# A change to a kernel

A Trainium2 kernel in raw Bass. Each change is traced through the code before it is run; then its result is given, and at the end why.

## The inputs

From the reference program:

~~~python
D_MODEL = 1024
BATCH = 1
SEQ = 256
DEPTH = 2
DEC_BATCH = 1
DEC_SEQ = 1024
PAST_LEN = 128
HEAD_DIM = 64
D_MIX = D_MODEL
D_DIL = 3 * D_MIX // 8
D_NA = D_MIX // 4
D_CONV = D_MIX - D_DIL - D_NA
N_DIL_HEADS = D_DIL // HEAD_DIM
N_NA_HEADS = D_NA // HEAD_DIM
D_IN = 3 * D_MIX
CONV_WIDTH = 3
DIL_BRANCHES = ((128, 1), (512, 4), (2048, 16))
DIL_BLOCK = 128
GRID_W = 64
NA_ROWS = 8
NA_COLS = 16
NA_COL_BLOCK = 16
NA_KEY_COLS = 32
ROPE_THETA = 10000.0
D_FF = -(-8 * D_MODEL // (3 * 256)) * 256
RMS_EPS = 1e-6
kernel_name = 'hybrid_bidir_conv_dilated_natten_encoder'
_drawn_inputs = setup_inputs
def setup_inputs(seed: int = 0) -> dict:
    key = jax.random.key(seed)
    ks = jax.random.split(key, 14)
    nrm = lambda k, shape, scale: jax.random.normal(k, shape, jnp.float32) * scale
    gain = lambda k: 1.0 + 0.05 * jax.random.normal(k, (DEPTH, D_MODEL), jnp.float32)
    return {
        'x_prompt': nrm(ks[0], (BATCH, SEQ, D_MODEL), 1.0),
        'x_sample': nrm(ks[1], (DEC_BATCH, DEC_SEQ, D_MODEL), 1.0),
        'g_pre_mix': gain(ks[2]),
        'w_in': nrm(ks[3], (DEPTH, D_MODEL, D_IN), D_MODEL ** -0.5),
        'conv_w': nrm(ks[4], (DEPTH, CONV_WIDTH, D_CONV), CONV_WIDTH ** -0.5),
        'rpb': nrm(ks[5], (DEPTH, N_NA_HEADS, 2 * NA_ROWS - 1, 2 * NA_COLS - 1), 0.2),
        'w_out': nrm(ks[6], (DEPTH, D_MIX, D_MODEL), D_MIX ** -0.5),
        'g_post_mix': gain(ks[7]),
        'g_pre_ffn': gain(ks[8]),
        'w_gate': nrm(ks[9], (DEPTH, D_MODEL, D_FF), D_MODEL ** -0.5),
        'w_up': nrm(ks[10], (DEPTH, D_MODEL, D_FF), D_MODEL ** -0.5),
        'w_down': nrm(ks[11], (DEPTH, D_FF, D_MODEL), D_FF ** -0.5),
        'g_post_ffn': gain(ks[12]),
    }
def setup_inputs(seed=0):
    import zlib
    import numpy as np
    out = dict(_drawn_inputs(seed))
    spreads = {}
    factors = {}
    for name, (base, spread) in spreads.items():
        noise = np.random.default_rng([zlib.crc32(name.encode()), seed]).standard_normal(out[name].shape)
        drawn = base * np.exp(spread * noise) if base else spread * noise
        out[name] = __import__('jax').numpy.asarray(drawn.astype(out[name].dtype))
    for name, factor in factors.items():
        out[name] = (out[name] * factor).astype(out[name].dtype)
    return out
~~~

## The kernel

This version passes the check below. Parts that the changes do not touch are left out, as marked.

~~~python
from contextlib import ExitStack
import numpy as np
import concourse.bass as bass
from concourse import mybir
F32 = mybir.dt.float32
F32R = mybir.dt.float32r
ALU = mybir.AluOpType
ACT = mybir.ActivationFunctionType
P = 128
DEPTH = 2
D = 1024
KT = D // P
S_SAMPLE, S_PROMPT = 1024, 256
T = S_SAMPLE + S_PROMPT
CHUNKS = ((0, 512), (512, 512), (1024, 256))
NCH = len(CHUNKS)
# ... lines 17 to 19 left out
D_IN = 3 * D
# ... lines 21 to 46 left out
SUM_BANK = 7
# ... lines 48 to 59 left out
class Numbered(dict):
    def __init__(self, keys):
        super().__init__()
        for key in keys:
            assert key not in self, key
            self[key] = len(self) + 1
        self.made = 0
    def step(self, key):
        self.made += 1
        assert self[key] == self.made, (key, self[key], self.made)
        return 1
# ... lines 71 to 80 left out
for L in range(DEPTH):
# ... lines 82 to 97 left out
SPLIT = Numbered(WEIGHTS)
# ... lines 99 to 109 left out
def gate_up(L, s, c=None):
# ... lines 111 to 116 left out
def last_stage(L):
    first = first_block(L + 1) if L + 1 < DEPTH else []
# ... lines 119 to 121 left out
def groups():
    order = first_block(0)
    for L in range(DEPTH):
# ... lines 125 to 136 left out
GROUP = Numbered(groups())
# ... lines 138 to 142 left out
YO_DONE = Numbered(OUT)
ACC_DONE = Numbered(DN)
FC = [(L, f, c) for L, kind, f, c in GU if kind == "u"]
GATES = [(L, f, c) for L, kind, f, c in GU if kind == "g"]
GATE, SIG, SGR = Numbered(GATES), Numbered(GATES), Numbered(GATES)
HID, HID_HI, HID_LO = Numbered(FC), Numbered(FC), Numbered(FC)
def drains():
    order = []
    for L in range(DEPTH):
# ... lines 152 to 156 left out
DRAIN = Numbered(drains())
ROPED = [g for g in DRAIN if g[1] in "kq" and g[2] in DIL]
SWAP, SINE, ROPE = Numbered(ROPED), Numbered(ROPED), Numbered(ROPED)
def splits():
    order = []
    for L in range(DEPTH):
# ... lines 163 to 167 left out
    return order
STACK_HI, STACK_LO = Numbered(splits()), Numbered(splits())
EVENTS = [(-1, "x", c) for c in range(NCH)]
for L in range(DEPTH):
    for ph in range(2):
        e = 2 * L + ph
        if e < 2 * DEPTH - 1:
            order = ("y0", "y1", "x0", "y2", "x1", "x2") if ph else ("y0", "x0", "y1", "y2", "x1", "x2")
# ... lines 176 to 182 stand in the diff
    return same[at - 1] if at else None
def between(first, second):
    order = []
    for item, n in first:
        order.append(item)
        for _ in range(n):
            order.append(second.pop(0))
    return order + second
# ... lines 191 to 194 left out
def squares():
    order = sum((eight(-1, "x", c) for c in range(NCH)), [])
    for L in range(DEPTH):
# ... lines 198 to 203 left out
        if L + 1 < DEPTH:
# ... lines 205 to 208 left out
SQUARE = Numbered(squares())
ON_VECTOR = [(2 * L + 1, "x", 0) for L in range(DEPTH - 1)]
ADD = Numbered([q for q in SQUARE if q[3] and q[:3] not in ON_VECTOR])
ADD_V = Numbered([q for q in SQUARE if q[3] and q[:3] in ON_VECTOR])
Z_STEPS = [q for q in SQUARE if q[1] == "x" and q[0] >= 0]
Z_LAST = [(2 * DEPTH - 1, "x", c, k) for c in range(NCH) for k in range(KT)]
Z_HALF = Numbered(Z_STEPS + Z_LAST)
Z = Numbered(Z_STEPS + Z_LAST)
XHI = Numbered([q for q in SQUARE if q[1] == "x"])
XLO = Numbered([q for q in SQUARE if q[1] == "x"])
TP_BASE = [0]
for nb in range(DEPTH * BLOCKS):
    TP_BASE.append(TP_BASE[-1] + quad_starts(units_of(nb % BLOCKS))[-1])
MIXED = Numbered([(L, c, n) for L in range(DEPTH) for c in range(NCH) for n in range(len(MIXED_PIECES))])
# ... lines 223 to 239 left out
def build(nc, xt, w_in, w_out, w_gate, w_up, w_down, gains, conv_w, rpb, tables, small, mixed,
          parked, out):
    with ExitStack() as ctx:
        at = [SCRATCH]
        def place(name, shape, dt=F32, offset=None):
            size = int(np.prod(shape[1:])) * 4
            if offset is None:
                offset, at[0] = at[0], at[0] + (size + 31) // 32 * 32
            assert offset + size <= TOP, (name, offset + size)
            return nc.alloc_sbuf_tensor_at(name, shape, dt, offset=offset)
        XH = [place(f"XH{c}", [P, KT, n], F32R) for c, (t0, n) in enumerate(CHUNKS)]
        x_at = at[0]
        XL = [place(f"XL{c}", [P, KT, n], F32R) for c, (t0, n) in enumerate(CHUNKS)]
        X = [place(f"X{c}", [P, KT, n], offset=x_at + KT * t0 * 4) for c, (t0, n) in enumerate(CHUNKS)]
        RS = place("RS", [P, T])
        w_at = at[0]
        at[0] += 5 * 8192
        EYE = place("EYE", [P, 2 * P + GRID_W])
# ... lines 258 to 264 stand in the diff
                [base + o for o in (91136, 57344, 65536, 73728, 32768)]
        WH = [place(f"WH{s}", [P, KT, P], F32R, offset=o) for s, o in enumerate(slots)]
        WL = [place(f"WL{s}", [P, KT, P], F32R, offset=o + 4096) for s, o in enumerate(slots)]
        RAW = [place(f"RAW{s}", [P, KT, P], offset=o + 4096) for s, o in enumerate(slots)]
        QS = [place(f"QS{h}", [P, T], F32R, offset=base + 5120 * h) for h in range(2)]
        KH = [place(f"KH{h}", [P, T], F32R, offset=base + 10240 + 5120 * h) for h in range(2)]
        KL = [place(f"KL{h}", [P, T], F32R, offset=base + 20480 + 5120 * h) for h in range(2)]
        V = place("V", [P, TILES, 2, P], F32R, offset=base + 30720)
        PR = place("PR", [P, 2, 1024], offset=base + 40960)
        pt = (w_at + 4 * 8192, base + 49152)
        PTH = [place(f"PTH{i}", [P, 2, 4, P], F32R, offset=o) for i, o in enumerate(pt)]
        PTL = [place(f"PTL{i}", [P, 2, 4, P], F32R, offset=o + 4096) for i, o in enumerate(pt)]
        TA = place("TA", [P, T + 4], offset=base + 57344)
        TB = place("TB", [P, T + 4], offset=base + 62496)
        TC = place("TC", [P, T + 4], offset=base + 67648)
        YB = place("YB", [P, T], offset=base + 72800)
        TAB = place("TAB", [P, 2 * T + 1920], offset=base + 77920)
        COS, SIN, LOG = TAB[:, 0:T], TAB[:, T:2 * T], TAB[:, 2 * T:]
        EB = place("EB", [P, 2, 14, GRID_W], offset=base + 77920)
        IB = place("IB", [P, 2, 10, GRID_W], offset=base + 85088)
        STAT = place("STAT", [P, 16], offset=base + 95840)
        NM, SM, RC, CW = STAT[:, 0:4], STAT[:, 4:8], STAT[:, 8:12], STAT[:, 12:15]
        OT = place("OT", [P, 2, HD], offset=base + 95904)
        YN = place("YN", [P, 2, P], offset=base + 96416)
        YO = [place(f"YO{c}", [P, KT, CHUNKS[c][1]], offset=base + o)
              for c, o in enumerate((0, 16384, 82944))]
        ACC = [place(f"ACC{c}", [P, KT, n], offset=base + KT * t0 * 4) for c, (t0, n) in enumerate(CHUNKS)]
        SQ = {k: place(f"SQ{k}", [P, 2, 512], offset=base + o) for k, o in (("y", 40960), ("x", 45056))}
        SS2 = place("SS2", [P, 256], offset=base + 81920)
        SS = {k: place(f"SS{k}", [P, 512], offset=base + o) for k, o in (("y", 49152), ("x", 51200))}
        RT = [place(f"RT{i}", [P, 512], offset=base + 53248 + 2048 * i) for i in range(2)]
        HH = [place(f"HH{t}", [P, T], F32R, offset=base + 57344 + 5120 * t) for t in range(2)]
        HL = [place(f"HL{t}", [P, T], F32R, offset=base + 67584 + 5120 * t) for t in range(2)]
        HF = [place(f"HF{t}", [P, T], offset=base + 67584 + 5120 * t) for t in range(2)]
        SG = place("SG", [P, T], offset=base + 77824)
        PS = ctx.enter_context(nc.psum_tensor("PS", [P, 8, 512], F32))
        def sem(name):
            return ctx.enter_context(nc.semaphore(name))
# ... lines 303 to 338 left out
        s_recip = sem("recip")
# ... lines 340 to 352 left out
        s_sig = sem("sig")
        s_sgr = sem("sgr")
        s_h = sem("h")
        s_hh = sem("hh")
        s_hl = sem("hl")
        s_acc = sem("acc")
        s_sq = sem("sq")
# ... lines 360 to 366 stand in the diff
        s_zh = sem("zh")
        s_z = sem("z")
        s_xh = sem("xh")
        s_xl = sem("xl")
        def final(unit):
            L, kind, i = unit
            return GROUP[(L, "d", i // 2, 2, KT - 1)] if kind == "d" else GROUP[unit + (2,)]
# ... lines 374 to 387 left out
        def span(c):
            return slice(CHUNKS[c][0], CHUNKS[c][0] + CHUNKS[c][1])
        block = ctx.enter_context(nc.Block())
        @block.sync
        def _(sp):
# ... lines 393 to 408 left out
            def chunk_of(flat, c):
                t0, n = CHUNKS[c]
# ... lines 411 to 421 left out
            def store(e, c):
                sp.wait_ge(s_z, Z[e, "x", c, KT - 1])
                dst = chunk_of(out if e == 2 * DEPTH - 1 else parked[e % 2], c)
# ... lines 425 to 430 left out
            def biases(L, j):
                sp.wait_ge(s_masked, NU * (BLOCKS * L + 3 + j))
                for half in range(2):
                    rows = slice(1, 15) if half == 0 else slice(0, 14)
                    for h in range(2):
                        sp.dma_start(EB[64 * half:64 * half + 64, h, :, :], rpb[L, 2 * j + h, :, rows, :]) \
# ... lines 437 to 451 left out
            for L in range(DEPTH):
# ... lines 453 to 470 left out
                for c, (t0, n) in enumerate(CHUNKS):
# ... lines 472 to 505 left out
                if L + 1 < DEPTH:
# ... lines 507 to 522 left out
            for c in range(NCH):
                sp.wait_ge(s_zst[c], 16 * 2 * DEPTH)
        @block.gpsimd
        def _(pool):
# ... lines 527 to 530 left out
                                        ALU.subtract).then_inc(s_lo, 1)
            def add(e, kind, c, k):
                if k == 0:
                    return
                n = CHUNKS[c][1]
                pool.wait_ge(s_sq, SQUARE[e, kind, c, k])
                if k > 1:
                    pool.wait_ge(s_add, ADD[e, kind, c, k - 1])
# ... lines 539 to 544 stand in the diff
                    .then_inc(s_sgr, SGR.step((L, f, c)))
            def gate_conv(L, j):
                for t0, n, o in CONV_PARTS:
                    pool.wait_ge(s_drained, DRAIN[L, "h", j, 2])
                    pool.wait_ge(s_edge, 3 * (3 * L + j + 1))
                    nc.gpsimd.tensor_tensor(TC[:, o:o + n], TA[:, t0:t0 + n], TB[:, t0:t0 + n],
                                            ALU.mult).then_inc(s_gated, 1)
            def convolved(L, j):
                for t0, n, o in CONV_PARTS:
                    pool.wait_ge(s_drained, DRAIN[L, "b", j, 2])
                    pool.wait_ge(s_tap, 3 * (3 * L + j + 1))
                    nc.gpsimd.tensor_tensor(TB[:, t0:t0 + n], TB[:, t0:t0 + n],
                                            TA[:, o - 1:o - 1 + n], ALU.mult).then_inc(s_convolved, 1)
            def mixed_low(L, c, m):
                b0, b1 = MIXED_PIECES[m]
                pool.wait_ge(s_mhi, MIXED[L, c, m])
                nc.gpsimd.tensor_tensor(XL[c][:, b0:b1, :], X[c][:, b0:b1, :],
                                        XH[c][:, b0:b1, :].bitcast(F32), ALU.subtract) \
# ... lines 563 to 571 stand in the diff
                for b in DIL:
                    if b:
                        low((L, "h", b))
                    low((L, "b", b))
                    low((L, "k", b + 1))
                    low((L, "q", b + 1))
                    gate_conv(L, b)
                    low((L, "v", b + 1))
# ... lines 580 to 585 left out
                for c, unit in ((0, 4), (1, 5), (2, None)):
                    for m in range(4):
                        mixed_low(L, c, m)
                    if unit:
                        low((L, "o", unit))
                low((L, "o", 6))
                low((L, "o", 7))
                e = 2 * L
# ... lines 594 to 599 stand in the diff
                            new += 1
                        if c == 1 and i == 7:
                            low((L, "g", 0))
# ... lines 603 to 618 stand in the diff
                        low((L, "u", f))
                    for c in range(NCH):
                        scaled_gate(L, 2 * s, c)
                    low((L, "d", 2 * s))
                    low((L, "d", 2 * s + 1))
                    for c in range(NCH):
                        scaled_gate(L, 2 * s + 1, c)
                f = 2 * END
                e = 2 * L + 1
                for i in (f, f + 1):
                    low((L, "g", i))
                    low((L, "u", i))
                scaled_gate(L, f, 0)
                scaled_gate(L, f + 1, 0)
                low((L, "d", f))
                low((L, "d", f + 1))
# ... lines 635 to 658 stand in the diff
                s = SLOT[unit]
                act.wait_ge(s_load[s], LOADED[unit])
                nc.scalar.activation(WH[s][:, :, :], RAW[s][:, :, :], ACT.Copy) \
                    .then_inc(s_hi, SPLIT.step(unit))
            def square(src, e, kind, c, k):
                n = CHUNKS[c][1]
                if k == 0:
                    before = earlier((e, kind, c))
                    if sums(e, kind, c) is SS2:
                        act.wait_ge(*added(KT - 1, e, kind, c - 1))
                    elif before:
                        act.wait_ge(s_sumd, SUMMED[before])
                    dst = sums(e, kind, c)[:, 0:n]
                else:
                    if k >= 3:
# ... lines 674 to 684 stand in the diff
                if kind == "y" and c == 2:
                    act.wait_ge(s_z, Z[e, "x", 0, KT - 1])
                dst = RT[c % 2][:, 0:n] if kind == "y" else RS[:, span(c)]
                nc.scalar.activation(dst, PS[:, SUM_BANK, 0:n], ACT.Copy) \
                    .then_inc(s_rstd, RSTD.step((e, kind, c)))
            def new_high(e, c, k):
                act.wait_ge(s_z, Z[e, "x", c, k])
                nc.scalar.activation(XH[c][:, k, :], stream(e)[c][:, k, :], ACT.Copy, scale=next_gain(e, k)) \
                    .then_inc(s_xh, XHI.step((e, "x", c, k)))
            def square_new(e, c, k):
                square(stream(e)[c][:, k, :], e, "x", c, k)
            def first_high(c, k):
                act.wait_ge(s_xin[k // 2 if c == 0 else 3 + c], 16)
                nc.scalar.activation(XH[c][:, k, :], ACC[c][:, k, :], ACT.Copy,
                                     scale=next_gain(-1, k)).then_inc(s_xh, XHI.step((-1, "x", c, k)))
            def swap(L, part, b, c):
# ... lines 701 to 703 left out
                ps = PS[:, bank_of(L, part, b, c), 0:CHUNKS[c][1]]
# ... lines 705 to 713 left out
            def split_k(L, b, c):
# ... lines 715 to 719 left out
                for h in range(2):
                    own = TB[64 * h:64 * h + 64, span(c)]
                    for half in (h, 1 - h):
                        ins = nc.scalar.activation(KH[h][64 * half:64 * half + 64, span(c)], own, ACT.Copy)
# ... lines 724 to 729 left out
            def split_v(nb, parts):
                for g in parts:
                    bank, a, n = VBANKS[g]
                    act.wait_ge(s_vt, 3 * nb + g + 1)
                    ps = PS[:, bank, 0:n * P].rearrange("p (t h d) -> p t h d", h=2, d=HD)
                    nc.scalar.activation(V[:, a:a + n, :, 0:HD], ps, ACT.Copy).then_inc(s_vh, 1)
            def attention(L, b, beside):
# ... lines 737 to 739 left out
                def exp(u):
                    i, h, k0, nkt = units[u]
                    act.wait_ge(s_masked, first + u + 1)
                    nc.scalar.activation(PR[:, u % 2, 0:nkt * P], PR[:, u % 2, 0:nkt * P], ACT.Exp,
                                         scale=-1.0, bias=NM[:, u % 4:u % 4 + 1],
                                         accum_out=SM[:, u % 4:u % 4 + 1]).then_inc(s_exped, 1)
                def o_low(u):
# ... lines 747 to 750 left out
                    nc.scalar.activation(OT[:, u % 2, :], PS[:, banks[u % 2], HD:P],
                                         ACT.Copy, scale=RC[:, u % 4:u % 4 + 1]).then_inc(s_o_tmp, 1)
                def y_block(i):
                    act.wait_ge(s_yt, TILES * nb + i + 1)
                    ps = PS[:, banks[1], 0:P]
                    if b == LAST:
                        c = min(i // 4, 2)
                        at = i * P - CHUNKS[c][0]
# ... lines 759 to 764 left out
                for u in range(NU + 2):
                    if u < NU:
                        for g, (a, n) in enumerate(quads(units[u][3])):
# ... lines 768 to 770 left out
                            nc.scalar.activation(
                                PTH[u % 2][:, g, 0:n, :].rearrange("p t q -> p (t q)"),
                                PS[:, 4 + g, 0:n * P], ACT.Copy).then_inc(s_pth, 1)
# ... lines 774 to 791 left out
            def out_drain(L, c, i):
                e, n = 2 * L, CHUNKS[c][1]
                ps = PS[:, OUT_BANK(c, i), 0:n]
# ... lines 795 to 801 left out
            def hidden_high(L, f, c):
                act.wait_ge(s_h, HID[L, f, c])
                nc.scalar.activation(HH[f % 2][:, span(c)], HF[f % 2][:, span(c)], ACT.Copy) \
                    .then_inc(s_hh, HID_HI.step((L, f, c)))
# ... lines 806 to 810 left out
            high((0, "k", 0))
            for k in range(KT):
                first_high(0, k)
                if k in (3, 5):
                    high((0, "q" if k == 3 else "v", 0))
            for c in (1, 2):
                for k in range(KT):
                    first_high(c, k)
# ... lines 819 to 827 stand in the diff
            high((0, "h", 0))
            for L in range(DEPTH):
                e = 2 * L - 1
# ... lines 831 to 837 stand in the diff
                split_k(L, 0, 0)
                split_q(L, 0, 0)
                swap(L, "k", 0, 2)
                swap(L, "q", 0, 2)
                for c in (1, 2):
                    split_k(L, 0, c)
                    split_q(L, 0, c)
# ... lines 845 to 884 left out
                    if b != LAST:
                        store_block(L, b)
                high((L, "o", 6))
                high((L, "o", 7))
                e = 2 * L
                for c in range(NCH):
                    new = squared = 0
# ... lines 892 to 898 stand in the diff
                            new += 1
                        for _ in range(SQUARE_PACE[i] if c == 1 else 0):
                            square_new(e, 0, squared)
                            squared += 1
# ... lines 903 to 916 stand in the diff
                    square_new(e, 1, k)
# ... lines 918 to 933 stand in the diff
                    silu(L, f, 2)
                    hidden_high(L, f, 2)
                for s in range(1, END):
                    for f in (2 * s, 2 * s + 1):
                        high((L, "g", f))
                        high((L, "u", f))
                    for f in (2 * s, 2 * s + 1):
# ... lines 941 to 945 left out
                        for c in range(NCH):
                            hidden_high(L, f, c)
                f = 2 * END
                e = 2 * L + 1
                more_layers = L + 1 < DEPTH
# ... lines 951 to 953 left out
                silu(L, f, 0)
                hidden_high(L, f, 0)
                silu(L, f + 1, 0)
                high((L, "d", f))
                high((L, "d", f + 1))
                hidden_high(L, f + 1, 0)
                silu(L, f, 1)
# ... lines 961 to 967 stand in the diff
                silu(L, f + 1, 1)
                for k in range(2, 3) if more_layers else ():
                    new_high(e, 0, k)
                hidden_high(L, f + 1, 1)
                silu(L, f, 2)
                for k in range(KT):
                    square_acc(L, 1, k)
                    if more_layers and k in (1, 3, 5):
                        new_high(e, 0, 3 + k // 2)
                if more_layers:
# ... lines 978 to 984 stand in the diff
                hidden_high(L, f + 1, 2)
                if more_layers:
                    for k in range(KT):
# ... lines 988 to 994 stand in the diff
                    for k in range(4):
                        square_acc(L, 2, k)
                    new_high(e, 1, 4)
                    for k in range(4, KT):
# ... lines 999 to 1025 stand in the diff
                if k > 1:
                    dve.wait_ge(s_addv, ADD_V[e, kind, c, k - 1])
                nc.vector.tensor_tensor(SS[kind][:, 0:n], SS[kind][:, 0:n], SQ[kind][:, k % 2, 0:n],
                                        ALU.add).then_inc(s_addv, ADD_V.step((e, kind, c, k)))
            def step(e, c, k):
                Y = stream(e)[c]
                if k == 0:
                    dve.wait_ge(s_rstd, RSTD[e, "y", c])
                    dve.wait_ge(s_res[c], 16 * (e + 1))
                    if e % 2 == 0:
                        dve.wait_ge(s_yo, YO_DONE[e // 2, "o", KT - 1, c])
                if k < KT:
                    key, z = (e, "x", c, k), Y[:, k, :]
                    nc.vector.scalar_tensor_tensor(z, z, post_gain(e, k), RT[c % 2][:, 0:CHUNKS[c][1]],
                                                   ALU.mult, ALU.mult).then_inc(s_zh, Z_HALF.step(key))
                    dve.wait_ge(s_zh, Z_HALF[key])
                    nc.vector.tensor_tensor(z, z, X[c][:, k, :], ALU.add).then_inc(s_z, Z.step(key))
                if k and e < 2 * DEPTH - 1:
                    key = (e, "x", c, k - 1)
                    dve.wait_ge(s_xh, XHI[key])
                    nc.vector.scalar_tensor_tensor(XL[c][:, k - 1, :], Y[:, k - 1, :], next_gain(e, k - 1),
                                                   XH[c][:, k - 1, :].bitcast(F32), ALU.mult,
                                                   ALU.subtract).then_inc(s_xl, XLO.step(key))
# ... lines 1049 to 1055 left out
            def norm_tables(L, c):
                if c == 0:
                    dve.wait_ge(s_tab, 16 * (L + 1))
                dve.wait_ge(s_rstd, RSTD[2 * L - 1, "x", c])
# ... lines 1060 to 1062 left out
            def drain(L, part, b, c):
# ... lines 1064 to 1079 left out
                ps = PS[:, bank_of(*key), 0:CHUNKS[c][1]]
# ... lines 1081 to 1086 left out
            def rope(L, part, b, c):
# ... lines 1088 to 1099 left out
                nc.vector.tensor_tensor(Z, Z, turned, ALU.add).then_inc(s_rope, ROPE.step(key))
            def low_k(L, b, c):
                dve.wait_ge(s_stack_hi, STACK_HI[L, "k", b, c])
                for h in range(2):
                    own = slice(64 * h, 64 * h + 64)
                    for half in (h, 1 - h):
                        ins = nc.vector.tensor_tensor(KL[h][64 * half:64 * half + 64, span(c)],
# ... lines 1107 to 1116 left out
            def split_v(nb):
                for g, (bank, a, n) in enumerate(VBANKS):
                    dve.wait_ge(s_vh, 3 * nb + g + 1)
                    ps = PS[:, bank, 0:n * P].rearrange("p (t h d) -> p t h d", h=2, d=HD)
                    nc.vector.tensor_tensor(V[:, a:a + n, :, HD:P], ps, V[:, a:a + n, :, 0:HD].bitcast(F32),
                                            ALU.subtract).then_inc(s_vl, 1)
            def attention(L, b, table, beside=None):
# ... lines 1124 to 1126 left out
                def mask(u):
# ... lines 1128 to 1132 left out
                    ps = PS[:, 2 * (u % 2):2 * (u % 2) + 2, :].rearrange("p b n -> p (b n)")
                    nc.vector.tensor_tensor_reduce(PR[:, u % 2, 0:nkt * P], ps[:, 0:nkt * P],
                                                   table(i, h, nkt), -1.0, 3e38, ALU.add, ALU.min,
                                                   NM[:, u % 4:u % 4 + 1]).then_inc(s_masked, 1)
                def normalise(u):
# ... lines 1138 to 1141 left out
                    nc.vector.scalar_tensor_tensor(YN[:, i % 2, h * HD:h * HD + HD],
                                                   PS[:, banks[u % 2], 0:HD],
                                                   RC[:, u % 4:u % 4 + 1], OT[:, u % 2, :],
                                                   ALU.mult, ALU.add).then_inc(s_y, 1)
                def y_low(i):
                    c = min(i // 4, 2)
                    at = i * P - CHUNKS[c][0]
                    dve.wait_ge(s_yb, TILES * nb + i + 1)
                    nc.vector.tensor_tensor(XL[c][:, LAST, at:at + P], PS[:, banks[1], 0:P],
# ... lines 1151 to 1155 left out
                for u in range(NU + 2):
                    if beside is not None:
                        beside(u)
                    if u < NU:
                        for g, (a, n) in enumerate(quads(units[u][3])):
                            dve.wait_ge(s_pth, tp + starts[u] + g + 1)
                            high = PTH[u % 2][:, g, 0:n, :].rearrange("p t q -> p (t q)")
                            nc.vector.tensor_tensor(
                                PTL[u % 2][:, g, 0:n, :].rearrange("p t q -> p (t q)"),
                                PS[:, 4 + g, 0:n * P], high.bitcast(F32), ALU.subtract) \
# ... lines 1166 to 1168 left out
                    if u < NU:
                        dve.wait_ge(s_exped, first + u + 1)
                        nc.vector.reciprocal(RC[:, u % 4:u % 4 + 1], SM[:, u % 4:u % 4 + 1]) \
# ... lines 1172 to 1185 left out
            def gate(L, f, c):
                dve.wait_ge(s_group, GROUP[L, "g", f, c])
                nc.vector.tensor_tensor(SG[:, span(c)], PS[:, bank_of(L, "g", f, c), 0:CHUNKS[c][1]],
                                        RS[:, span(c)], ALU.mult).then_inc(s_gate, GATE.step((L, f, c)))
            def hidden(L, f, c):
                dve.wait_ge(s_group, GROUP[L, "u", f, c])
                dve.wait_ge(s_sgr, SGR[L, f, c])
                nc.vector.tensor_tensor(HF[f % 2][:, span(c)], PS[:, bank_of(L, "u", f, c), 0:CHUNKS[c][1]],
# ... lines 1194 to 1198 left out
            def accumulate(L, s, c, k):
# ... lines 1200 to 1202 left out
                dve.wait_ge(s_group, GROUP[key])
                ps = PS[:, bank_of(*key), 0:CHUNKS[c][1]]
                if s == 0:
                    ins = nc.vector.tensor_copy(ACC[c][:, k, :], ps)
                else:
                    ins = nc.vector.tensor_tensor(ACC[c][:, k, :], ACC[c][:, k, :], ps, ALU.add)
                ins.then_inc(s_acc, ACC_DONE.step(key))
            nc.vector.memset(EPSC[:, :], EPS).then_inc(s_eps, 1)
# ... lines 1211 to 1217 stand in the diff
                    if c == 2:
                        low_k(L, 0, 0)
                        low_q(L, 0, 0)
                    norm_tables(L, c)
# ... lines 1222 to 1229 stand in the diff
                    low_k(L, 0, c)
                    low_q(L, 0, c)
                for b in range(BLOCKS):
                    if b and b in DIL:
                        drain(L, "k", b, 0)
                        rope(L, "k", b, 0)
                        drain(L, "k", b, 1)
                        rope(L, "k", b, 1)
# ... lines 1238 to 1254 left out
                    if b in DIL:
                        for c in range(NCH):
                            drain(L, "c", b, c)
                        def convolution(u):
# ... lines 1259 to 1269 left out
                            if u in (11, 13):
                                tap = {11: 0, 13: 2}[u]
                                dve.wait_ge(s_tap, 3 * (3 * L + b) + (1 if tap == 0 else 2))
                                nc.vector.scalar_tensor_tensor(TA[:, 0:T + 1], TC[:, tap:tap + T + 1],
                                                               CW[:, tap:tap + 1], TA[:, 0:T + 1],
                                                               ALU.mult, ALU.add).then_inc(s_tap, 1)
# ... lines 1276 to 1278 left out
                    else:
# ... lines 1280 to 1296 left out
                        nc.vector.tensor_tensor(e3, e3, cmask.unsqueeze(1).to_broadcast([P, 28, GRID_W]),
                                                ALU.add).then_inc(s_biased, 1)
                        dve.wait_ge(s_biased, done + 1)
                        nc.vector.tensor_copy(IB[:, :, :, :], EB[:, :, 2:12, :]).then_inc(s_biased, 1)
                        dve.wait_ge(s_biased, done + 2)
                        nc.vector.memset(IB[0:64, :, 8:10, :], MASKED).then_inc(s_biased, 1)
                        nc.vector.memset(IB[64:128, :, 0:1, :], MASKED).then_inc(s_biased, 1)
                        nc.vector.memset(IB[64:128, :, 9:10, :], MASKED).then_inc(s_biased, 1)
# ... lines 1305 to 1331 stand in the diff
                    gate(L, f, 2)
                    hidden(L, f, 2)
                for c in range(NCH):
                    for k in range(KT):
                        accumulate(L, 0, c, k)
                for s in range(1, END):
                    for f in (2 * s, 2 * s + 1):
# ... lines 1339 to 1346 left out
                e = 2 * L + 1
                more_layers = L + 1 < DEPTH
                gate(L, f, 0)
                hidden(L, f, 0)
                gate(L, f + 1, 0)
                hidden(L, f + 1, 0)
                gate(L, f, 1)
# ... lines 1354 to 1360 stand in the diff
                step(e, 0, 2)
                hidden(L, f + 1, 1)
                gate(L, f, 2)
                for k in range(KT):
                    accumulate(L, END, 1, k)
                    if k in (1, 3, 5):
# ... lines 1367 to 1373 stand in the diff
                if more_layers:
                    for k in range(1, KT):
# ... lines 1376 to 1383 stand in the diff
                    for k in range(4, KT):
                        accumulate(L, END, 2, k)
                    for k in range(5, KT + 1):
                        step(e, 1, k)
                else:
                    for k in range(4):
                        step(e, 1, k)
                    for k in range(KT):
# ... lines 1392 to 1401 stand in the diff
                    dve.wait_ge(s_rstd, RSTD[e, "x", 0])
        @block.tensor
        def _(pe):
            def products(out, wh, wl, xh, xl, first, last):
                nc.tensor.matmul(out, wh, xh, start=first, stop=False)
                nc.tensor.matmul(out, wh, xl, start=False, stop=False)
                return nc.tensor.matmul(out, wl, xh, start=False, stop=last)
            def tiles(key, ts, order=tuple(range(KT))):
                c, s = key[3], SLOT[key[:3]]
                out = PS[:, bank_of(*key), 0:CHUNKS[c][1]]
# ... lines 1412 to 1427 left out
            def sum_squares(e, kind, c):
                pe.wait_ge(*added(KT - 1, e, kind, c))
                if SUMMED[e, kind, c] > 1:
                    pe.wait_ge(s_rstd, SUMMED[e, kind, c] - 1)
                for j in range(CHUNKS[c][1] // P):
                    last = nc.tensor.matmul(PS[:, SUM_BANK, j:j + 1], sums(e, kind, c)[:, j * P:(j + 1) * P],
                                            ones[:, 0:1], start=True, stop=True)
                last.then_inc(s_sumd, SUMMED.step((e, kind, c)))
            def spread(e, kind, c):
                pe.wait_ge(s_inverted, INVERTED[e, kind, c])
                for j in range(CHUNKS[c][1] // P):
                    last = nc.tensor.transpose(PS[:, SUM_BANK, j * P:(j + 1) * P],
                                               RI[:, j:j + 1].to_broadcast([P, P]), ident)
                last.then_inc(s_spread, SPREAD.step((e, kind, c)))
# ... lines 1442 to 1478 left out
            def turn_v(nb):
                for g, (bank, a, n) in enumerate(VBANKS):
                    if g == 2:
                        pe.wait_ge(s_vl, 3 * nb + 1)
                    for j in range(n):
                        t = a + j
                        last = nc.tensor.transpose(PS[:, bank, j * P:(j + 1) * P],
                                                   YB[:, t * P:(t + 1) * P], ident)
                    last.then_inc(s_vt, 1)
            def attention(L, b, beside=None):
# ... lines 1489 to 1491 left out
                def scores(u):
# ... lines 1493 to 1496 left out
                    for a, n in quads(nkt):
                        keys = slice((k0 + a) * P, (k0 + a + n) * P)
                        bank = PS[:, 2 * (u % 2) + a // 4, 0:n * P]
# ... lines 1500 to 1502 left out
                def turn(u):
# ... lines 1504 to 1507 left out
                    for g, (a, n) in enumerate(quads(nkt)):
                        for j in range(n):
                            last = nc.tensor.transpose(
                                PS[:, 4 + g, j * P:(j + 1) * P],
                                PR[:, u % 2, (a + j) * P:(a + j + 1) * P], ident)
                        last.then_inc(s_tp, 1)
                def values(u):
# ... lines 1515 to 1523 left out
                    o = PS[:, banks[u % 2], 0:P]
# ... lines 1525 to 1532 left out
                def turn_y(i):
                    pe.wait_ge(s_y, first + 2 * i + 2)
                    nc.tensor.transpose(PS[:, banks[1], 0:P], YN[:, i % 2, :], ident).then_inc(s_yt, 1)
# ... lines 1536 to 1584 left out
            def down_groups(L, s, c, event=None):
                t0, n = CHUNKS[c]
                pe.wait_ge(s_lo, SPLIT[L, "d", 2 * s + 1])
                pe.wait_ge(s_hl, HID_LO[L, 2 * s + 1, c])
                for k in range(KT):
# ... lines 1590 to 1595 left out
                    for t in range(2):
                        w = SLOT[L, "d", 2 * s + t]
                        last = products(PS[:, bank_of(*key), 0:n], WH[w][:, k, :], WL[w][:, k, :],
# ... lines 1599 to 1603 left out
            for L in range(DEPTH):
# ... lines 1605 to 1623 left out
                for b in range(BLOCKS):
# ... lines 1625 to 1627 left out
                    if b in DIL:
                        conv_first(L, b)
                        def convolution(u, half):
# ... lines 1631 to 1634 left out
                            if u % 2 == 0 and half == 0:
# ... lines 1636 to 1638 left out
                            t = 4 * (u % 2) + 2 * half
# ... lines 1640 to 1673 left out
                if L + 1 < DEPTH:
# ... lines 1675 to 1686 left out
def bank_of(L, kind, i, c, k=0):
    if kind in "kqv" or kind == "c":
        n = 9 + c if kind == "c" else 3 * c + "kqv".index(kind) if i == 0 else 3 * "kqv".index(kind) + c
        return n % 7 if i == 0 else n % 6
    if kind in "hb":
# ... lines 1692 to 1697 left out
def kernel(x_prompt, x_sample, g_pre_mix, w_in, conv_w, rpb, w_out, g_post_mix,
# ... lines 1699 to 1704 left out
    xt = np.concatenate([xt[:, :, t0:t0 + n].reshape(P, KT * n) for t0, n in CHUNKS], 1)
    def units(w):
        w = np.asarray(w)
        n = w.shape[2] // P
        return w.reshape(DEPTH, KT, P, n, P).transpose(0, 3, 2, 1, 4).reshape(DEPTH, n, P, KT * P)
    gains = np.stack([np.asarray(g) for g in (g_pre_mix, g_post_mix, g_pre_ffn, g_post_ffn)], 1)
    gains = gains.reshape(DEPTH * 4 * KT, P).T
    taps = np.asarray(conv_w).reshape(DEPTH, 3, D_CONV // P, P).transpose(0, 2, 3, 1)
# ... lines 1713 to 1716 left out
    arrays = {"xt": xt, "w_in": units(w_in), "w_out": units(w_out), "w_gate": units(w_gate),
              "w_up": units(w_up), "w_down": np.asarray(w_down).reshape(DEPTH, FT, P, D),
# ... lines 1719 to 1722 left out
    parked = [nc.dram_tensor(f"parked{i}", [P, KT * T], F32, kind="Internal").ap() for i in range(2)]
# ... lines 1724 to 1727 left out
    y = np.concatenate([y[:, KT * t0:KT * (t0 + n)].reshape(P, KT, n) for t0, n in CHUNKS], 2)
    y = np.ascontiguousarray(y.transpose(2, 1, 0).reshape(T, D))
    return y[S_SAMPLE:][None], y[:S_SAMPLE][None]
~~~

## The check

Each version is built for the chip and then run in the instruction-level simulator with its race detector on. The run must end, and the outputs must be finite and agree with the reference within bounds. A version can fail by a data race, a semaphore race, a deadlock, NaN or inf, wrong values, a read of memory that it has not written, or a refusal by the build. The simulator fills memory that was never written with NaN and refuses most reads of bytes that still belong to an earlier tile. The race detector takes semaphore waits and drains, with what follows from them, as order. Queue order serves between TensorE's matmuls and transposes, except in the row-tile case below; on another engine it does not order a compute instruction's write after an earlier compute instruction's read, whatever the distance. It also counts as data races, when nothing orders them, two engines on one PSUM bank and 32-partition quadrant, reads included; two matmuls from different row tiles of one tiling mode into one bank and quadrant; and two Pool instructions in which different Q7 cores both read or both write the same 16 partitions, the cores being counted from each operand's start partition. A wait on an engine's compute instruction covers its earlier compute instructions. Most reads of SBUF or PSUM bytes last written under another tensor's name are refused, padding included.

## Change 1, to the kernel above

~~~diff
--- before.py
+++ after.py
@@ -176,7 +176,7 @@
             EVENTS += [(e, k[0], int(k[1])) for k in order]
         else:
             EVENTS += [(e, "y", c) for c in range(NCH)]
-SUMMED, ROOTED, INVERTED, SPREAD, RSTD = (Numbered(EVENTS) for _ in range(5))
+SUMMED, MEANT, INVERTED, SPREAD, RSTD = (Numbered(EVENTS) for _ in range(5))
 def earlier(event):
     same = [ev for ev in EVENTS if ev[1] == event[1]]
     at = same.index(event)
@@ -258,7 +258,8 @@
         ident, ones, cmask = EYE[:, 0:P], EYE[:, P:2 * P], EYE[:, 2 * P:]
         G = place("G", [P, DEPTH * 4 * KT])
         EPSC = place("EPSC", [P, 1])
-        RQ = place("RQ", [P, 4])
+        TINY = place("TINY", [P, 8])
+        RQ, HALF = TINY[:, 0:4], TINY[:, 4:8]
         RI = place("RI", [P, 4])
         base = at[0]
         slots = [w_at + 8192 * s for s in range(5)] + \
@@ -360,7 +361,8 @@
         s_add = sem("add")
         s_addv = sem("addv")
         s_sumd = sem("sumd")
-        s_rooted = sem("rooted")
+        s_meant = sem("meant")
+        s_half = sem("half")
         s_inverted = sem("inverted")
         s_spread = sem("spread")
         s_rstd = sem("rstd")
@@ -539,6 +541,11 @@
                 into = sums(e, kind, c)[:, 0:n]
                 nc.gpsimd.tensor_tensor(into, into, SQ[kind][:, k % 2, 0:n], ALU.add) \
                     .then_inc(s_add, ADD.step((e, kind, c, k)))
+            def invert(e, kind, c):
+                nj = CHUNKS[c][1] // P
+                pool.wait_ge(s_meant, MEANT[e, kind, c])
+                nc.gpsimd.tensor_tensor(RI[:, 0:nj], RQ[:, 0:nj], HALF[:, 0:nj], ALU.pow) \
+                    .then_inc(s_inverted, INVERTED.step((e, kind, c)))
             def scaled_gate(L, f, c):
                 pool.wait_ge(s_sig, SIG[L, f, c])
                 nc.gpsimd.tensor_tensor(SG[:, span(c)], SG[:, span(c)], RS[:, span(c)], ALU.mult) \
@@ -563,9 +570,12 @@
                     .then_inc(s_mlo, 1)
             for part in "kqv":
                 low((0, part, 0))
+            nc.gpsimd.memset(HALF[:, :], -0.5).then_inc(s_half, 1)
+            pool.wait_ge(s_half, 1)
             for c in range(NCH):
                 for k in range(KT):
                     add(-1, "x", c, k)
+                invert(-1, "x", c)
             low((0, "c", 0))
             low((0, "h", 0))
             for L in range(DEPTH):
@@ -594,6 +604,10 @@
                 for c in range(NCH):
                     new = 0
                     for i in range(KT):
+                        if (c, i) in ((1, 1), (2, 3)):
+                            invert(e, "y", c - 1)
+                        if (c, i) == (2, 1):
+                            invert(e, "x", 0)
                         add(e, "y", c, i)
                         for _ in range(SQUARE_PACE[i] if c == 1 else 0):
                             add(e, "x", 0, new)
@@ -603,16 +617,22 @@
                         if c == 2 and i in (4, 5, 6):
                             low((L,) + {4: ("u", 0), 5: ("g", 1), 6: ("u", 1)}[i])
                 scaled_gate(L, 0, 0)
+                invert(e, "y", 2)
                 for k in range(KT):
                     add(e, "x", 1, k)
                 scaled_gate(L, 1, 0)
-                for k in range(KT):
+                invert(e, "x", 1)
+                for k in range(5):
+                    add(e, "x", 2, k)
+                scaled_gate(L, 0, 1)
+                for k in range(5, KT):
                     add(e, "x", 2, k)
                 low((L, "d", 0))
                 low((L, "d", 1))
-                for c in (1, 2):
-                    for f in (0, 1):
-                        scaled_gate(L, f, c)
+                scaled_gate(L, 1, 1)
+                invert(e, "x", 2)
+                scaled_gate(L, 0, 2)
+                scaled_gate(L, 1, 2)
                 for s in range(1, END):
                     for f in (2 * s, 2 * s + 1):
                         low((L, "g", f))
@@ -635,24 +655,30 @@
                 scaled_gate(L, f, 1)
                 for k in range(KT):
                     add(e, "y", 0, k)
+                invert(e, "y", 0)
                 scaled_gate(L, f + 1, 1)
                 scaled_gate(L, f, 2)
                 for k in range(KT):
                     add(e, "y", 1, k)
                 if L + 1 < DEPTH:
                     low((L + 1, "k", 0))
+                invert(e, "y", 1)
+                if L + 1 < DEPTH:
                     scaled_gate(L, f + 1, 2)
                     low((L + 1, "q", 0))
                     low((L + 1, "v", 0))
+                    invert(e, "x", 0)
                     for kind, c in (("y", 2), ("x", 1), ("x", 2)):
                         for k in range(KT):
                             add(e, kind, c, k)
+                        invert(e, kind, c)
                     low((L + 1, "c", 0))
                     low((L + 1, "h", 0))
                 else:
                     scaled_gate(L, f + 1, 2)
                     for k in range(KT):
                         add(e, "y", 2, k)
+                    invert(e, "y", 2)
         @block.scalar
         def _(act):
             def high(unit):
@@ -674,11 +700,11 @@
                         act.wait_ge(*added(k - 2, e, kind, c))
                     dst = SQ[kind][:, k % 2, 0:n]
                 nc.scalar.activation(dst, src, ACT.Square).then_inc(s_sq, SQUARE.step((e, kind, c, k)))
-            def root(e, kind, c):
+            def mean(e, kind, c):
                 act.wait_ge(s_sumd, SUMMED[e, kind, c])
                 nj = CHUNKS[c][1] // P
-                nc.scalar.activation(RQ[:, 0:nj], PS[:, SUM_BANK, 0:nj], ACT.Sqrt, scale=1.0 / D,
-                                     bias=EPSC[:, 0:1]).then_inc(s_rooted, ROOTED.step((e, kind, c)))
+                nc.scalar.activation(RQ[:, 0:nj], PS[:, SUM_BANK, 0:nj], ACT.Identity, scale=1.0 / D,
+                                     bias=EPSC[:, 0:1]).then_inc(s_meant, MEANT.step((e, kind, c)))
             def keep(e, kind, c):
                 n = CHUNKS[c][1]
                 act.wait_ge(s_spread, SPREAD[e, kind, c])
@@ -819,9 +845,9 @@
                 for k in range(KT):
                     square(ACC[c - 1][:, k, :], -1, "x", c - 1, k)
                 if c == 1:
-                    root(-1, "x", 0)
-            keep(-1, "x", 0)
-            root(-1, "x", 1)
+                    mean(-1, "x", 0)
+                    keep(-1, "x", 0)
+            mean(-1, "x", 1)
             for k in range(KT):
                 square(ACC[2][:, k, :], -1, "x", 2, k)
             high((0, "c", 0))
@@ -831,7 +857,7 @@
                 swap(L, "k", 0, 0)
                 swap(L, "q", 0, 0)
                 keep(e, "x", 1)
-                root(e, "x", 2)
+                mean(e, "x", 2)
                 swap(L, "k", 0, 1)
                 swap(L, "q", 0, 1)
                 keep(e, "x", 2)
@@ -892,7 +918,7 @@
                     for i in range(KT):
                         out_drain(L, c, i)
                         if (c, i) in ((1, 0), (2, 2)):
-                            root(e, "y", c - 1)
+                            mean(e, "y", c - 1)
                             keep(e, "y", c - 1)
                         for _ in range(HIGH_PACE[c][i] if c else 0):
                             new_high(e, c - 1, new)
@@ -903,14 +929,14 @@
                         if c == 1 and i == 7:
                             high((L, "g", 0))
                         if (c, i) == (2, 0):
-                            root(e, "x", 0)
+                            mean(e, "x", 0)
                             keep(e, "x", 0)
                         if c == 2 and i in (4, 5, 6):
                             high((L,) + {4: ("u", 0), 5: ("g", 1), 6: ("u", 1)}[i])
                 for k in range(new, KT):
                     new_high(e, 1, k)
                 silu(L, 0, 0)
-                root(e, "y", 2)
+                mean(e, "y", 2)
                 keep(e, "y", 2)
                 for k in range(KT):
                     new_high(e, 2, k)
@@ -918,16 +944,20 @@
                 hidden_high(L, 0, 0)
                 silu(L, 1, 0)
                 hidden_high(L, 1, 0)
-                for k in range(KT):
+                mean(e, "x", 1)
+                keep(e, "x", 1)
+                for k in range(3):
                     square_new(e, 2, k)
-                root(e, "x", 1)
-                keep(e, "x", 1)
                 silu(L, 0, 1)
+                for k in range(3, 6):
+                    square_new(e, 2, k)
+                hidden_high(L, 0, 1)
+                for k in range(6, KT):
+                    square_new(e, 2, k)
                 high((L, "d", 0))
                 high((L, "d", 1))
-                hidden_high(L, 0, 1)
                 silu(L, 1, 1)
-                root(e, "x", 2)
+                mean(e, "x", 2)
                 keep(e, "x", 2)
                 hidden_high(L, 1, 1)
                 for f in (0, 1):
@@ -961,7 +991,7 @@
                 for k in range(KT):
                     square_acc(L, 0, k)
                 hidden_high(L, f, 1)
-                root(e, "y", 0)
+                mean(e, "y", 0)
                 keep(e, "y", 0)
                 for k in range(2) if more_layers else ():
                     new_high(e, 0, k)
@@ -978,7 +1008,7 @@
                     high((L + 1, "k", 0))
                 hidden_high(L, f, 2)
                 silu(L, f + 1, 2)
-                root(e, "y", 1)
+                mean(e, "y", 1)
                 for k in (6, 7) if more_layers else ():
                     new_high(e, 0, k)
                 keep(e, "y", 1)
@@ -988,7 +1018,7 @@
                         square_new(e, 0, k)
                     high((L + 1, "q", 0))
                     high((L + 1, "v", 0))
-                    root(e, "x", 0)
+                    mean(e, "x", 0)
                     for k in range(4):
                         new_high(e, 1, k)
                     keep(e, "x", 0)
@@ -999,27 +1029,23 @@
                         square_acc(L, 2, k)
                     for k in range(5, KT):
                         new_high(e, 1, k)
-                    root(e, "y", 2)
+                    mean(e, "y", 2)
                     keep(e, "y", 2)
                     for k in range(KT):
                         new_high(e, 2, k)
                         square_new(e, 1, k)
                     for k in range(KT):
                         square_new(e, 2, k)
-                    root(e, "x", 1)
+                    mean(e, "x", 1)
                     high((L + 1, "c", 0))
                     high((L + 1, "h", 0))
                 else:
                     for k in range(KT):
                         square_acc(L, 2, k)
-                    root(e, "y", 2)
+                    mean(e, "y", 2)
                     keep(e, "y", 2)
         @block.vector
         def _(dve):
-            def recip(e, kind, c):
-                nj = CHUNKS[c][1] // P
-                dve.wait_ge(s_rooted, ROOTED[e, kind, c])
-                nc.vector.reciprocal(RI[:, 0:nj], RQ[:, 0:nj]).then_inc(s_inverted, INVERTED.step((e, kind, c)))
             def add_square(e, kind, c, k):
                 n = CHUNKS[c][1]
                 dve.wait_ge(s_sq, SQUARE[e, kind, c, k])
@@ -1211,7 +1237,6 @@
             dve.wait_ge(s_gains, 16)
             for c in range(NCH):
                 first_low(c)
-            recip(-1, "x", 0)
             for L in range(DEPTH):
                 e = 2 * L - 1
                 for c in range(NCH):
@@ -1222,8 +1247,6 @@
                     drain(L, "k", 0, c)
                     drain(L, "q", 0, c)
                     drain(L, "v", 0, c)
-                    if c < 2:
-                        recip(e, "x", c + 1)
                     rope(L, "k", 0, c)
                     rope(L, "q", 0, c)
                 for c in (1, 2):
@@ -1305,27 +1328,21 @@
                         dve.wait_ge(s_biased, done + 5)
                         attention(L, b, na_table)
                 e = 2 * L
-                recip(e, "y", 0)
                 for k in range(KT + 1):
                     step(e, 0, k)
-                recip(e, "x", 0)
-                recip(e, "y", 1)
                 for k in range(KT + 1):
                     step(e, 1, k)
                 dve.wait_ge(s_rstd, RSTD[e, "x", 0])
                 gate(L, 0, 0)
-                recip(e, "y", 2)
                 for k in range(KT + 1):
                     step(e, 2, k)
                 hidden(L, 0, 0)
                 gate(L, 1, 0)
                 hidden(L, 1, 0)
-                recip(e, "x", 1)
                 dve.wait_ge(s_rstd, RSTD[e, "x", 1])
                 gate(L, 0, 1)
                 hidden(L, 0, 1)
                 gate(L, 1, 1)
-                recip(e, "x", 2)
                 hidden(L, 1, 1)
                 dve.wait_ge(s_rstd, RSTD[e, "x", 2])
                 for f in (0, 1):
@@ -1354,7 +1371,6 @@
                 for k in range(KT):
                     accumulate(L, END, 0, k)
                 hidden(L, f, 1)
-                recip(e, "y", 0)
                 for k in range(2):
                     step(e, 0, k)
                 gate(L, f + 1, 1)
@@ -1367,7 +1383,6 @@
                         step(e, 0, 3 + k // 2)
                 hidden(L, f, 2)
                 gate(L, f + 1, 2)
-                recip(e, "y", 1)
                 for k in range(6, KT + 1):
                     step(e, 0, k)
                 hidden(L, f + 1, 2)
@@ -1376,8 +1391,6 @@
                         add_square(e, "x", 0, k)
                     for k in range(4):
                         step(e, 1, k)
-                        if k == 0:
-                            recip(e, "x", 0)
                     for k in range(4):
                         accumulate(L, END, 2, k)
                     step(e, 1, 4)
@@ -1392,10 +1405,6 @@
                         accumulate(L, END, 2, k)
                     for k in range(4, KT + 1):
                         step(e, 1, k)
-                        if k == 6:
-                            recip(e, "y", 2)
-                if more_layers:
-                    recip(e, "y", 2)
                 for k in range(KT + 1):
                     step(e, 2, k)
                 if more_layers:
~~~

### Trace

1. The hunks, in order.
- ROOTED becomes MEANT, over the same EVENTS.
- RQ `[P, 4]` becomes TINY `[P, 8]`, viewed as RQ (columns 0:4) and HALF (4:8).
- s_rooted becomes s_meant, and s_half is added.
- Pool gains `invert` (RI = RQ pow HALF).
- Pool start: memset of HALF, a wait, and an `invert` after each chunk's adds.
- Pool output stage: inverts for y0, x0 and y1 inside the loop.
- Pool after it: y2, x1 and x2 inverts, with x2's adds split around `scaled_gate(L, 0, 1)`.
- Pool end of layer: inverts for y0, y1, x0, then y2, x1, x2.
- ACT `root` becomes `mean` (Identity, scale 1/D, bias EPSC).
- ACT start: `keep(-1, "x", 0)` moves into the c == 1 trip.
- ACT first feed-forward stage: mean and keep of x1 move before the x2 squares, which are interleaved with silu and hidden_high.
- The remaining ACT hunks only rename.
- DVE loses `recip` and every call to it.

2. Space and names. RQ took 16 bytes, rounded to 32; TINY takes 8 × 4 = 32, so nothing after it moves. RQ and HALF are both views of TINY. HALF's writer is `nc.gpsimd.memset(HALF[:, :], -0.5).then_inc(s_half, 1)`, and `pool.wait_ge(s_half, 1)` precedes every invert. Closed.

3. Operands. `invert` reads TINY and writes RI, all SBUF and all starting at partition 0. The PSUM operand stays with ACT, so the rule in the Trainium skill's "PSUM — Partial Sum Buffer" that GpSimd cannot touch PSUM is kept. The skill does not say whether a Pool tensor_tensor takes pow. The value is sound: (sum/D + eps)^(-0.5) equals the reciprocal of the old root.

4. Could RQ, RI or SUM_BANK be overwritten too early? `sum_squares` has `pe.wait_ge(s_rstd, SUMMED[e, kind, c] - 1)`. RSTD comes from `keep`, which waits SPREAD; `spread` waits INVERTED; `invert` waits MEANT; `mean` waits SUMMED. One event is therefore finished before the next event's sums write the bank, its mean writes RQ or its invert writes RI. The chain closes all three, whichever engine inverts.

5. The removed DVE block carried only the wait on s_rooted and the increment of s_inverted; Pool now supplies both roles. What changes is that Pool, an in-order queue, stops at each `invert` until ACT reaches the matching `mean`. The Trainium skill's "Trainium Architecture — The Big Picture" gives each engine its own instruction stream, with semaphores as the synchronisation. Each invert must therefore be compared with the adds behind it and the ACT instructions in front of its mean.

6. Start. Pool: adds of (-1,x,0), invert x0, adds x1, invert x1, adds x2, invert x2. ACT: squares c = 0, mean x0, keep x0, squares c = 1, mean x1, then squares c = 2. Each mean stands before the next chunk's squares, so no square in front of it needs an add behind the blocked invert. Invert (-1,x,2) waits for the mean in the layer loop, after swaps of chunk 0. The tensor queue's placement around these events is left out, so that part is not settled here.

7. Output stage. Pool's invert y0 stands at (1,1), and ACT's mean y0 at (1,0). Invert x0 stands at (2,1), its mean at (2,0). Invert y1 stands at (2,3), its mean at (2,2). Before (2,3) Pool runs adds y2 up to k = 2. SQUARE_PACE and the body of `out_drain` are left out; the printed lines show no cycle.

8. First feed-forward stage. ACT: mean x1, keep x1, squares x2 0–2, silu(0,1), squares 3–5, hidden_high(0,1), squares 6–7. Pool: invert x1, adds 0–4, scaled_gate(0,1), adds 5–7. Square 5 needs add 3, which is ahead of the gate. hidden_high(0,1) needs `hidden`, which needs SGR(0,1), after add 4; add 4 needs square 4, already issued. Square 7 needs add 5, behind a gate whose silu precedes it on ACT. This interleaving completes, and the SIG and SGR order stays (0,1), (1,1), (0,2), (1,2).

9. End of layer 0, e = 1, first half. Pool's invert y0 follows adds y0, and ACT's mean y0 follows square_acc 0 and hidden_high(f,1). Invert y1 follows low(k), and mean y1 follows high(k) and silu(f+1,2). Invert x0 follows low(q) and low(v), and mean x0 follows their highs. The x0 adds are on DVE by ON_VECTOR. No circle there.

10. End of layer 0, second half. Pool now runs `for kind, c in (("y", 2), ("x", 1), ("x", 2)):` with eight calls of `add` and then `invert(e, kind, c)`. The sequence is adds y2, invert y2, adds x1, invert x1, adds x2, invert x2. ACT runs square_acc 2, mean y2, keep y2; then `new_high(e, 2, k)` with `square_new(e, 1, k)` for k = 0..7; then `square_new(e, 2, k)` for k = 0..7; only then `mean(e, "x", 1)`.

11. Does ACT get through the x2 squares while Pool waits in invert x1? `square` has `if k >= 3:` with `act.wait_ge(*added(k - 2, e, kind, c))`. For (1, x, 2), k = 0, 1 and 2 need no x2 add. At k = 3 ACT waits for ADD[1, x, 2, 1]. ON_VECTOR holds only (1, x, 0), so that add belongs to Pool, and Pool issues it after invert (1, x, 1). That invert has `pool.wait_ge(s_meant, MEANT[e, kind, c])`, met only by ACT's mean (1, x, 1), which stands behind the stalled k = 3 and four more squares.

12. Could anything else supply either count? s_meant is incremented only by `mean`, and the Numbered step asserts one increment per event. s_add's next value comes only from Pool's `add`. In the version before, the adds of x1 and x2 ran straight on and DVE did the inversion, so ACT's late root of x1 cost nothing. Here Pool and ACT hold each other, whatever the timing.

13. Weighing. Storage and ordering hold through the chain in step 4, and the other printed placements show no circle. The circle at the end of layer 0 is certain on every schedule: ACT square (1,x,2,3) → Pool add (1,x,2,1) → Pool invert (1,x,1) → ACT mean (1,x,1) → the same square. The forecast is a deadlock there, with the pow operand's support a lesser doubt.

Verdict before the run: it deadlocks (chance of passing: 3 in 100).

### Result

The version deadlocked.

~~~text
DeadlockException: Deadlock detected!
simulate(): machine quiescent with 52 timeline(s) still parked — deadlock:
  core 0 I-1338: parked on SemWait { wait: SyncWait { sync_type: semaphore, id: 180, ant_name: Some("meant"), wait_mode: sem_ge_imm, wait_value: Some(14), wait_reg: None }, receive_overhead_ns: 35 }
  core 0 I-23274: parked on SemWait { wait: SyncWait { sync_type: semaphore, id: 182, ant_name: Some("inverted"), wait_mode: sem_ge_imm, wait_value: Some(14), wait_reg: None }, receive_overhead_ns: 29 }
~~~

## Trying a fix

Step 11 found this fault. `meant` 14 is event (1, "x", 1), on which Pool's `invert` parks; `inverted` 14 is that event's `spread`. The repair here frees Pool's x2 adds from that inversion; reordering Pool keeps ACT's sequence unchanged.

~~~diff
--- before.py
+++ after.py
@@ -672,5 +672,8 @@
                         for k in range(KT):
                             add(e, kind, c, k)
-                        invert(e, kind, c)
+                        if kind == "y":
+                            invert(e, kind, c)
+                    invert(e, "x", 1)
+                    invert(e, "x", 2)
                     low((L + 1, "c", 0))
                     low((L + 1, "h", 0))
~~~

Pool now issues all x1 and x2 adds before it waits for `meant` 14, so ACT passes its x2 squares and reaches `mean(e, "x", 1)`. The `INVERTED` and `ADD` orders stay as numbered. `low((L + 1, "c", 0))` still stands behind the x2 inversion, as at the start, which the run passed. The remaining risks are a circle in left-out tensor lines and the accuracy of pow, neither reached by the failed run. Chance of passing: 84 in 100.

The patched version passed the check.

The run confirms that the circle is gone, that the remaining inversions end and that the outputs with Pool's pow agree within the bounds; the patched version was not run on a chip. The patch cures the fault and adds no semaphore wait. It gives up inverting x1 before Pool's x2 adds, though ACT's `mean(e, "x", 1)` already stood behind the x2 squares.

## Why change 1 failed

The deciding rule is that Pool's and ACT's queues each run in order, so a semaphore wait also holds back everything behind it, and a circle of such waits cannot end. Before the change DVE did the inversion, so Pool's adds never stood behind a wait for ACT's late root. The message prints two of the 52 parked timelines, Pool's invert and the tensor engine's spread; that ACT stands at square (1, x, 2, 3) follows from the code, and the patch that frees Pool's adds bears it out. A chip would hang too (not run), as the Trainium skill's "Trainium Architecture — The Big Picture" has engines synchronise only through semaphores.

The trace in hindsight. The forecast of the trace was right: steps 10 to 12 decided it and hold. Step 6 left the tensor queue's placement at the start open, and step 7 rested on the left-out `out_drain` and SQUARE_PACE. The patched version keeps both places unchanged and ends, so neither holds a circle. It also keeps `ALU.pow` on Pool, so the doubt in steps 3 and 13 is settled for the build and the simulator, not for the chip.

To carry over. When work moves to another engine's in-order queue, compare each new wait with what stands behind it there, and check that the signalling engine needs none of that before it signals; here square k needed add k - 2 of the next chunk.
